# A change to a kernel

A Trainium2 kernel in Tile. Each change is traced through the code before it is run; then its result is given, and at the end why.

## The inputs

From the reference program:

~~~python
D_MODEL = 1024
BATCH = 1
SEQ = 256
DEPTH = 2
RWKV_HEADS = 8
RWKV_HEAD_DIM = 64
RWKV_WIDTH = RWKV_HEADS * RWKV_HEAD_DIM
DECAY_LORA = 64
AAA_LORA = 64
GATE_LORA = 128
RWKV_GN_EPS = 64e-5
RWKV_COLS = 3 * RWKV_WIDTH + DECAY_LORA + AAA_LORA + GATE_LORA
CONF_WIDTH = 256
CONF_CONV_WIDTH = 31
CONF_COLS = 2 * CONF_WIDTH
SHORT_WIDTH = 256
SHORT_CONV_WIDTH = 3
SHORT_COLS = 3 * SHORT_WIDTH
N_BRANCHES = 3
GATE_COLS = N_BRANCHES * D_MODEL
IN_COLS = RWKV_COLS + CONF_COLS + SHORT_COLS + GATE_COLS
D_FF = 2816
N_EXPERTS = 8
TOP_K = 2
EXPERT_FF = 2816
MOE_BLOCK = 256
LN_EPS = 1e-5
kernel_name = "hybrid_rwkv7_conformer_shortconv_moe_deepnorm"
~~~

The reference program's inputs, by name, type and shape:

~~~text
x: float32 [1, 256, 1024]
w_in: float32 [2, 1024, 6144]
rwkv_mu: float32 [2, 1792]
rwkv_w0: float32 [2, 512]
rwkv_w2: float32 [2, 64, 512]
rwkv_a0: float32 [2, 512]
rwkv_a2: float32 [2, 64, 512]
rwkv_g2: float32 [2, 128, 512]
rwkv_k_k: float32 [2, 512]
rwkv_k_a: float32 [2, 512]
rwkv_r_k: float32 [2, 8, 64]
rwkv_ln_g: float32 [2, 512]
rwkv_ln_b: float32 [2, 512]
rwkv_w_o: float32 [2, 512, 1024]
conf_dw: float32 [2, 31, 256]
conf_dw_b: float32 [2, 256]
conf_ln_g: float32 [2, 256]
conf_ln_b: float32 [2, 256]
conf_w_o: float32 [2, 256, 1024]
short_dw: float32 [2, 3, 256]
short_w_o: float32 [2, 256, 1024]
w_out: float32 [2, 1024, 1024]
ln1_g: float32 [2, 1024]
ln1_b: float32 [2, 1024]
ffn_w_gate: float32 [1, 1024, 2816]
ffn_w_up: float32 [1, 1024, 2816]
ffn_w_down: float32 [1, 2816, 1024]
moe_router: float32 [1, 1024, 8]
moe_w_gate: float32 [1, 8, 1024, 2816]
moe_w_up: float32 [1, 8, 1024, 2816]
moe_w_down: float32 [1, 8, 2816, 1024]
ln2_g: float32 [2, 1024]
ln2_b: float32 [2, 1024]
~~~

## The kernel

This version passes the check below. Parts that the changes do not touch are left out, as marked.

~~~python
import math
from contextlib import ExitStack
import numpy as np
import concourse.bass as bass
import concourse.bacc as bacc
import concourse.tile as tile
from concourse import mybir
from concourse.bass_utils import run_bass_kernel_spmd
F32 = mybir.dt.float32
F32R = mybir.dt.float32r
U32 = mybir.dt.uint32
I32 = mybir.dt.int32
AF = mybir.ActivationFunctionType
OP = mybir.AluOpType
AX = mybir.AxisListType
PSUM = bass.MemoryType.PSUM
D = 1024
T = 256
DEPTH = 2
NH = 8
CH = 4
FF = 2816
NE = 8
NJ = FF // 256
ALPHA = (2.0 * DEPTH) ** 0.25
# ... lines 26 to 43 left out
def pack(inp):
# ... lines 45 to 91 left out
    wst = np.stack(units)
# ... lines 93 to 104 left out
    lnp = np.stack([np.stack([f[n + "_g"][l], f[n + "_b"][l]]) for l in range(DEPTH) for n in ("ln1", "ln2")])
    router = f["moe_router"][0].reshape(8, 128, NE).transpose(1, 0, 2)
    arr = {
        "xtok": x.reshape(2, 128, D),
        "xT": x.T.reshape(8, 128, T).transpose(1, 0, 2),
        "wst": wst, "par": par, "lora": lora, "lnp": lnp, "router": router,
    }
    return {k: np.ascontiguousarray(v) for k, v in arr.items()}
class Net:
    A_TAGS = ("a", "Pi", "QR", "XV", "r", "k", "kk", "v", "RH")
    def __init__(self, ctx, tc, A, out, dbg=None, stop=None):
        self.ctx, self.tc, self.nc, self.A, self.out = ctx, tc, tc.nc, A, out
        self.dbg, self.stop = dbg or {}, stop
        nc = tc.nc
        self.unit = 0
        self.cst = ctx.enter_context(tc.tile_pool(name="cst", bufs=1))
        self.act = ctx.enter_context(tc.tile_pool(name="act", bufs=1))
        self.ring = ctx.enter_context(tc.tile_pool(name="ring", bufs=RING))
        self.hl = ctx.enter_context(tc.tile_pool(name="hl", bufs=HL))
        self.psA = ctx.enter_context(tc.tile_pool(name="psA", bufs=3, space=PSUM))
        self.psB = ctx.enter_context(tc.tile_pool(name="psB", bufs=5, space=PSUM))
        self.rings = [(self.ring, RING)]
        self.hls = [(self.hl, HL)]
        self.nhl = 0
    def dump(self, name, ap):
        if name in self.dbg:
            self.nc.sync.dma_start(self.dbg[name], ap)
    def pa(self):
        return self.psA.tile([128, 512], F32, name="pa")
    def pb(self):
        return self.psB.tile([128, 512], F32, name="pb")
    def fetch(self):
        pool = self.pick(self.rings, self.unit)
        raw = pool.tile([128, 2048], F32, name="raw")
        self.nc.sync.dma_start(raw, self.A["wst"][self.unit])
        self.unit += 1
        return raw
# ... lines 142 to 147 left out
    def split(self, src):
        pool = self.pick(self.hls, self.nhl)
        self.nhl += 1
        hi = pool.tile([128, 1024], F32R, name="hi")
        self.nc.scalar.copy(hi, src)
        lo = pool.tile([128, 1024], F32R, name="lo")
        self.nc.vector.tensor_sub(lo, src, hi)
        return hi, lo
    def halves(self):
        raw = self.fetch()
        for h in range(2):
            yield self.split(raw[:, h * 1024:(h + 1) * 1024])
    def mm3(self, out, lh, ll, rh, rl, start, stop):
        mm = self.nc.tensor.matmul
        mm(out, lhsT=lh, rhs=rh, start=start, stop=False)
        mm(out, lhsT=lh, rhs=rl, start=False, stop=False)
        mm(out, lhsT=ll, rhs=rh, start=False, stop=stop)
    def stt(self, out, a, s, b, op0=OP.mult, op1=OP.add):
        self.nc.vector.scalar_tensor_tensor(out, a, s, b, op0=op0, op1=op1)
    def hilo(self, pool, src, shape, name, bufs=None):
        hi = pool.tile(shape, F32R, name=name + "h", bufs=bufs)
        lo = pool.tile(shape, F32R, name=name + "l", bufs=bufs)
        self.nc.scalar.copy(hi, src)
        self.nc.vector.tensor_sub(lo, src, hi)
        return hi, lo
    def constants(self):
        with self.tc.tile_pool(name="tmpc", bufs=1, side="right") as tp:
            self.constants_(tp)
    def constants_(self, tp):
        nc, cst, A = self.nc, self.cst, self.A
        jp = tp.tile([128, 128], I32, name="jp")
        nc.gpsimd.iota(jp, pattern=[[1, 128]], base=0, channel_multiplier=-1)
# ... lines 180 to 186 stand in the diff
        nc.gpsimd.iota(si, pattern=[[0, 1]], base=0, channel_multiplier=1)
        tf = tp.tile([128, 128], F32, name="tf")
        nc.vector.tensor_copy(tf, ti)
        pf = tp.tile([128, 1], F32, name="pf")
        nc.vector.tensor_copy(pf, si)
        half = tp.tile([128, 1], F32, name="half")
        nc.vector.tensor_scalar(half, pf, 64.0, None, op0=OP.is_ge)
        sf = tp.tile([128, 1], F32, name="sf")
        self.stt(sf, half, -64.0, pf)
        mask = cst.tile([128, 128], F32, name="mask")
        self.mask = mask
        nc.vector.tensor_scalar(mask[:, 0:64], tf[:, 0:64], sf, None, op0=OP.is_gt)
        nc.vector.tensor_scalar(mask[:, 64:128], tf[:, 0:64], sf, None, op0=OP.is_ge)
        sb = tp.tile([128, 1], F32, name="sb")
        ci = tp.tile([128, 1], I32, name="ci")
        nc.vector.tensor_single_scalar(ci, si, 4, op=OP.logical_shift_right)
        nc.vector.tensor_single_scalar(ci, ci, 3, op=OP.bitwise_and)
        nc.vector.tensor_copy(sb, ci)
        tb = tp.tile([128, 64], F32, name="tb")
        tbi = tp.tile([128, 64], I32, name="tbi")
        nc.gpsimd.iota(tbi, pattern=[[1, 4], [0, 16]], base=0, channel_multiplier=0)
        nc.vector.tensor_copy(tb, tbi)
        m1 = cst.tile([128, 64], F32, name="m1")
        m2 = cst.tile([128, 64], F32, name="m2")
        s2 = tp.tile([128, 1], F32, name="s2")
        t2 = tp.tile([128, 64], F32, name="t2")
        nc.vector.tensor_scalar(s2, sb, 2.0, None, op0=OP.is_ge)
        nc.vector.tensor_scalar(t2, tb, 2.0, None, op0=OP.is_ge)
        nc.vector.tensor_scalar(m2, t2, s2, None, op0=OP.is_gt)
        nc.vector.tensor_scalar(m1, tb, sb, None, op0=OP.is_gt)
        nc.vector.tensor_sub(m1, m1, m2)
        self.m1, self.m2 = m1, m2
        self.od = cst.tile([128, 1], F32, name="od")
        nc.vector.tensor_single_scalar(ci, si, 1, op=OP.bitwise_and)
        nc.vector.tensor_copy(self.od, ci)
        self.ev = cst.tile([128, 1], F32, name="ev")
        nc.vector.tensor_scalar(self.ev, self.od, -1.0, 1.0, op0=OP.mult, op1=OP.add)
        self.nev = cst.tile([128, 1], F32, name="nev")
        nc.vector.tensor_scalar(self.nev, self.ev, -1.0, None, op0=OP.mult)
        eyei = tp.tile([128, 256], I32, name="eyei")
        nc.gpsimd.iota(eyei, pattern=[[1, 16], [-1, 16]], base=0, channel_multiplier=0)
        self.eye = cst.tile([128, 16, 16], F32, name="eye")
        nc.vector.tensor_scalar(self.eye.rearrange("p a b -> p (a b)"), eyei, 0.0, None, op0=OP.is_equal)
        self.bd = cst.tile([128, 128], F32, name="bd")
# ... lines 231 to 233 left out
        self.bdm = cst.tile([128, 128], F32, name="bdm")
        nc.vector.tensor_scalar(self.bdm, self.bd, 1.0 / 64.0, None, op0=OP.mult)
        self.hs = cst.tile([128, 4, 8], F32, name="hs")
# ... lines 237 to 240 left out
        self.hsm = cst.tile([128, 4, 8], F32, name="hsm")
        nc.vector.tensor_scalar(self.hsm, self.hs, 1.0 / 64.0, None, op0=OP.mult)
        pt = self.pb()
        self.hsT = cst.tile([8, 4, 128], F32, name="hsT")
        for i in range(4):
            nc.tensor.transpose(pt[0:8, i * 128:(i + 1) * 128], self.hs[:, i, :], self.ident)
        nc.scalar.copy(self.hsT.rearrange("p a b -> p (a b)"), pt[0:8, :])
        self.onc = cst.tile([128, 128], F32, name="onc")
        nc.vector.memset(self.onc, 1.0 / 256.0)
        self.rst = cst.tile([128, 256], F32, name="rst")
        nc.vector.memset(self.rst, 1.0)
        nc.vector.memset(self.rst.rearrange("p (c t) -> p c t", t=64)[:, :, 0:1], 0.0)
        self.Sbd = [cst.tile([128, 4, 2, 64], F32, name=f"Sbd{i}") for i in range(2)]
        for t in self.Sbd:
            nc.vector.memset(t, 0.0)
        self.eps = cst.tile([128, 2], F32, name="eps")
        nc.vector.memset(self.eps[:, 0:1], LN_EPS)
# ... lines 258 to 267 left out
    def load_x(self):
        nc, A = self.nc, self.A
        with self.tc.tile_pool(name="xin", bufs=1) as xp:
            xf = xp.tile([128, 8, T], F32, name="xf")
            nc.scalar.dma_start(xf, A["xT"])
            self.xTh = self.act.tile([128, 8, T], F32R, name="xTh")
            self.xTl = self.act.tile([128, 8, T], F32R, name="xTl")
# ... lines 275 to 284 left out
        ps = self.pa()
        for c, hl in enumerate(self.halves()):
            self.proj(ps[:, c * 256:(c + 1) * 256], hl)
        return ps
    def mixer(self, l):
        nc, tc = self.nc, self.tc
        W, WA_ = self.rwb, self.rw
        def t4(name, dt=F32, bufs=None):
            return (WA_ if name in self.A_TAGS else W).tile([128, 4, T], dt, name=name, bufs=bufs)
        lora = self.ring.tile([128, 2048], F32, name="raw")[:, 0:1024]
        nc.sync.dma_start(lora, self.A["lora"][l])
        dst = {"r": t4("r"), "k": t4("k"), "v": t4("v")}
# ... lines 297 to 299 left out
            t = W.tile([128, T], F32, name="sh", bufs=2)
# ... lines 301 to 306 left out
        Pi = t4("Pi")
        g = t4("g")
        def lora_part():
# ... lines 310 to 313 left out
            for i in range(0, 4, 2):
# ... lines 315 to 318 left out
                for j in range(2):
                    nc.scalar.activation(a[:, i + j], ps[:, j * T:(j + 1) * T], AF.Sigmoid,
                                         bias=self.p(l, "a0", i + j))
            for i in range(0, 4, 2):
# ... lines 323 to 326 left out
                for j in range(2):
                    nc.scalar.activation(sig[:, i + j], ps[:, j * T:(j + 1) * T], AF.Sigmoid,
                                         bias=self.p(l, "w0", i + j))
# ... lines 330 to 352 left out
        kk = t4("kk")
# ... lines 354 to 357 left out
        ps = self.pb()
# ... lines 359 to 363 left out
        QR = WA_.tile([128, 4, CH, 2, 64], F32, name="QR")
        BK = [W.tile([128, 4, 2, 64], F32, name="BK", bufs=5) for _ in range(CH)]
# ... lines 366 to 368 left out
            t = W.tile([128, T], F32, name="sh", bufs=2)
# ... lines 370 to 394 left out
        XV = WA_.tile([128, CH, NH, 64], F32, name="XV")
# ... lines 396 to 412 left out
        M = W.tile([128, 2, 2, NH, 128], F32, name="M")
# ... lines 414 to 423 left out
        for c in range(CH):
# ... lines 425 to 427 left out
            BKt.append(W.tile([128, NH, 64], F32, name="BK", bufs=5))
            nc.scalar.copy(BKt[c].rearrange("p h t -> p (h t)"), ps)
        self.dump(f"M{l}", M)
        y = WA_.tile([128, 16, 32], F32, name="kk")
        for q in range(4):
            par = 1 if q < 2 else 0
            src = M[32 * q:32 * q + 32, par].rearrange("p c h t -> p (c h) t")
            src = src[:, :, 32 * (q % 2):32 * (q % 2) + 32].rearrange("p s (b t) -> p t s b", b=2)
# ... lines 436 to 440 left out
        tmp = W.tile([128, 256], F32, name="tmpT")
# ... lines 442 to 446 left out
        TT = WA_.tile([128, 16, 64], F32, name="r")
# ... lines 448 to 450 left out
        for dstT, view in ((TT, "p t s -> p t s"), (TN, "p t s -> p s t")):
            E = WA_.tile([128, 16, 2, 16], F32, name="RH")
            src = Tm if dstT is TT else Tm.rearrange("p t s -> p s t")
# ... lines 454 to 477 left out
        U = W.tile([128, 16, 64], F32, name="tmp", bufs=2)
        for b, ps in enumerate(sysmm(LT[0], TN)):
# ... lines 480 to 486 left out
        U = W.tile([128, 16, 64], F32, name="tmp", bufs=2)
        for b, ps in enumerate(sysmm(LT[1], TN)):
# ... lines 489 to 496 left out
        for c in range(CH):
# ... lines 498 to 517 left out
            if c + 1 < CH:
# ... lines 519 to 524 left out
                pv = ps[:, 0:256].rearrange("p (a t) -> p a t", a=4)
# ... lines 526 to 556 left out
        ps = self.pb()
        for i in range(4):
            nc.tensor.matmul(ps[0:8, 0:T], lhsT=self.hsm[:, i], rhs=sq[:, i], start=i == 0, stop=i == 3)
        rs = W.tile([8, T], F32, name="d2")
# ... lines 561 to 581 left out
        self.xo = []
# ... lines 583 to 586 left out
    def fill(self, l):
        nc, tc = self.nc, self.tc
        self.ybc = self.act.tile([128, 8, T], F32, name="ybc")
        yc = self.act.tile([128, 8, T], F32, name="ga")
        with tc.tile_pool(name="fl", bufs=1) as W:
            u = W.tile([128, 2, T + 30], F32, name="u")
            nc.gpsimd.memset(u[:, :, 0:30], 0.0)
            for i, pair in enumerate(PROJ_B):
                ps = self.proj2()
                sg = W.tile([128, T], F32, name="sg", bufs=2)
# ... lines 597 to 601 left out
            for i, pair in enumerate(PROJ_C):
                ps = self.proj2()
                if i < 2:
                    sg = W.tile([128, T], F32, name="sg", bufs=2)
# ... lines 606 to 612 left out
            for n in range(8):
                ps = self.proj2()
                nc.scalar.activation(self.ybc[:, n], ps[:, 0:T], AF.Sigmoid)
                nc.scalar.activation(yc[:, n], ps[:, T:2 * T], AF.Sigmoid)
            self.ysh, self.ysl = self.hilo(W, sy, [128, 2, T], "ys")
            cv = W.tile([128, 2, T], F32, name="cv")
            for i in range(2):
                nc.vector.tensor_scalar(cv[:, i], u[:, i, 0:T], self.p(l, "dw", 31 * i), self.p(l, "dw_b", i),
                                        op0=OP.mult, op1=OP.add)
                for j in range(1, 31):
                    self.stt(cv[:, i], u[:, i, j:j + T], self.p(l, "dw", 31 * i + j), cv[:, i])
            ps = self.pa()
# ... lines 625 to 630 left out
            ps = self.pa()
            for i in range(2):
                nc.tensor.matmul(ps[:, 0:T], lhsT=self.onc, rhs=sq[:, i], start=i == 0, stop=i == 1)
            rs = W.tile([128, T], F32, name="sg", bufs=2)
            nc.scalar.activation(rs, ps[:, 0:T], AF.Sqrt, bias=self.eps[:, 0:1])
            nc.vector.reciprocal(rs, rs)
            for i in range(2):
                nc.vector.tensor_mul(cv[:, i], cv[:, i], rs)
                nc.vector.tensor_scalar(cv[:, i], cv[:, i], self.p(l, "cln_g", i), self.p(l, "cln_b", i),
                                        op0=OP.mult, op1=OP.add)
            nc.scalar.activation(sq, cv, AF.Sigmoid)
            nc.vector.tensor_mul(cv, cv, sq)
            self.dump(f"cv{l}", cv)
            self.ych, self.ycl = self.hilo(W, cv, [128, 2, T], "ys")
            for o, yh, yl in ((yc, self.ysh, self.ysl), (self.ybc, self.ych, self.ycl)):
                for hn, (hi, lo) in enumerate(self.halves()):
                    for n in range(0, 4, 2):
                        ps = self.pa()
                        for j in range(2):
                            for k in range(2):
                                s = slice(((n + j) * 2 + k) * 128, ((n + j) * 2 + k + 1) * 128)
                                self.mm3(ps[:, j * T:(j + 1) * T], hi[:, s], lo[:, s], yh[:, k], yl[:, k], k == 0, k == 1)
                        r = o[:, 4 * hn + n:4 * hn + n + 2].rearrange("p a t -> p (a t)")
                        nc.vector.tensor_mul(r, r, ps)
                        if o is self.ybc:
                            r2 = yc[:, 4 * hn + n:4 * hn + n + 2].rearrange("p a t -> p (a t)")
                            nc.vector.tensor_add(r, r, r2)
        self.ga = self.act.tile([128, 8, T], F32, name="ga")
        for n in range(4):
            ps = self.proj2()
            nc.scalar.activation(self.ga[:, 2 * n:2 * n + 2].rearrange("p a t -> p (a t)"), ps, AF.Sigmoid)
    def merge(self, l):
        nc = self.nc
        mh = self.rw.tile([128, 8, T], F32R, name="QR")
        ml = self.rw.tile([128, 8, T], F32R, name="XV")
        for g in range(2):
            raw = self.fetch()
            for hn in range(2):
                hi, lo = self.split(raw[:, hn * 1024:(hn + 1) * 1024])
                n = 4 * g + 2 * hn
                ps = self.pa()
                for j in range(2):
                    for k in range(4):
                        s = slice((j * 4 + k) * 128, (j * 4 + k + 1) * 128)
                        self.mm3(ps[:, j * T:(j + 1) * T], hi[:, s], lo[:, s], self.yah[:, k], self.yal[:, k],
                                 k == 0, k == 3)
                s = slice(n, n + 2)
                t = self.rw.tile([128, 2, T], F32, name="RH")
                nc.vector.tensor_mul(t, ps.rearrange("p (a t) -> p a t", a=2), self.ga[:, s])
                nc.vector.tensor_add(t, t, self.ybc[:, s])
                nc.scalar.copy(mh[:, s], t)
                nc.vector.tensor_sub(ml[:, s], t, mh[:, s])
        self.acc = [self.pb() for _ in range(4)]
        hl = []
        for u in range(4):
# ... lines 686 to 726 stand in the diff
                k = 4 * g + j
# ... lines 728 to 743 stand in the diff
            hl2 = W.tile([128, 2, T], F32R, name="hl2", bufs=3)
            for f in range(2):
                ps = self.proj2()
                sg = W.tile([128, T], F32, name="fs", bufs=2)
                nc.scalar.activation(sg, ps[:, 0:T], AF.Silu)
                nc.vector.tensor_mul(sg, sg, ps[:, T:2 * T])
                nc.scalar.copy(hh[:, f], sg)
                nc.vector.tensor_sub(hl2[:, f], sg, hh[:, f])
            todo.append((j, hh, hl2, list(self.halves())))
            if self.acc is None:
                self.acc = [self.pb() for _ in range(4)]
            if 1 <= j < NJ - 1:
# ... lines 756 to 846 stand in the diff
            for m in range(2):
                nc.tensor.transpose(ps[:, m * 128:(m + 1) * 128], oh[:, m, i * 128:(i + 1) * 128], self.identr)
            nc.scalar.copy(oht[:, i], ps[:, 0:T])
# ... lines 850 to 888 stand in the diff
                for u in range(2):
                    raw = self.fetch()
                    for h in range(2):
                        hi, lo = self.split(raw[:, h * 1024:(h + 1) * 1024])
                        for kk in range(2):
                            k = 4 * u + 2 * h + kk
                            s = slice(kk * 512, (kk + 1) * 512)
                            self.mm3(ps, got[0][e % 2][:, k], got[1][e % 2][:, k], hi[:, s], lo[:, s], k == 0, k == 7)
                sg = W.tile([128, 256], F32, name="fs", bufs=2)
# ... lines 898 to 904 stand in the diff
                    nc.tensor.transpose(pt[:, f * 128:(f + 1) * 128], sg[:, f * 128:(f + 1) * 128], self.ident)
                hh = W.tile([128, 2, 128], F32R, name="hh", bufs=2)
                hl2 = W.tile([128, 2, 128], F32R, name="hl2", bufs=2)
                pv = pt[:, 0:256].rearrange("p (a t) -> p a t", a=2)
                nc.scalar.copy(hh, pv)
# ... lines 910 to 986 stand in the diff
        self.load_x()
# ... lines 988 to 993 stand in the diff
                self.mixer(l)
            with tc.tile_pool(name=f"ring{l}", bufs=RING2, reuse_waits="tile") as R, \
# ... lines 996 to 1034 stand in the diff
    A, feed = {}, {}
    for k, v in arrays.items():
        feed[f"in_{k}"] = v
        A[k] = nc.dram_tensor(f"in_{k}", v.shape, mybir.dt.from_np(v.dtype), kind="ExternalInput").ap()
    out = nc.dram_tensor("out_0_dram", (2, 128, D), F32, kind="ExternalOutput").ap()
    with tile.TileContext(nc) as tc:
        with ExitStack() as ctx:
            Net(ctx, tc, A, out).run()
    r = run_bass_kernel_spmd(nc, [feed], core_ids=[0])
    return r.results[0]["out_0_dram"].reshape(1, T, D)
~~~

## The check

Each version is built for the chip and then run in the instruction-level simulator with its race detector on. The run must end, and the outputs must be finite and agree with the reference within bounds. A version can fail by a data race, a semaphore race, a deadlock, NaN or inf, wrong values, a read of memory that it has not written, or a refusal by the build. The simulator fills memory that was never written with NaN and refuses most reads of bytes that still belong to an earlier tile. Tile gives a tile its slot at its first write; tiles of one tag take their slots in the order in which the code first writes them, while other ready work may be reordered; a deadlock over slots is found when the kernel is built. The race detector takes semaphore waits and drains, with what follows from them, as order. Queue order serves between TensorE's matmuls and transposes, except in the row-tile case below; on another engine it does not order a compute instruction's write after an earlier compute instruction's read, whatever the distance. It also counts as data races, when nothing orders them, two engines on one PSUM bank and 32-partition quadrant, reads included; two matmuls from different row tiles of one tiling mode into one bank and quadrant; and two Pool instructions in which different Q7 cores both read or both write the same 16 partitions, the cores being counted from each operand's start partition. A wait on an engine's compute instruction covers its earlier compute instructions. Most reads of SBUF or PSUM bytes last written under another tensor's name are refused, padding included.

## Change 1, to the kernel above

~~~diff
--- before.py
+++ after.py
@@ -180,7 +180,7 @@
         self.ident = cst.tile([128, 128], F32, name="ident")
         nc.vector.tensor_scalar(self.ident, jp, 0.0, None, op0=OP.is_equal)
         self.upper = cst.tile([128, 128], F32, name="upper")
-        nc.vector.tensor_scalar(self.upper, jp, 0.0, None, op0=OP.is_gt)
+        nc.vector.tensor_scalar(self.upper, jp, 0.0, None, op0=OP.is_ge)
         ti = tp.tile([128, 128], I32, name="ti")
         nc.gpsimd.iota(ti, pattern=[[0, 2], [1, 64]], base=0, channel_multiplier=0)
         si = tp.tile([128, 1], I32, name="si")
@@ -686,41 +686,50 @@
             hl += list(self.halves())
             for k in (2 * u, 2 * u + 1):
                 self.out_mm(mh[:, k, 0:128], ml[:, k, 0:128], hl[k], 0, k, 7)
-        for k in range(8):
-            self.out_mm(mh[:, k, 128:256], ml[:, k, 128:256], hl[k], 1, k, 7)
-    def out_mm(self, lh, ll, hl, m, k, last):
         for n in range(2):
+            for k in range(8):
+                self.out_mm(mh[:, k, 128:256], ml[:, k, 128:256], hl[k], 1, k, 7, (n,))
+    def out_mm(self, lh, ll, hl, m, k, last, ns=(0, 1)):
+        for n in ns:
             s = slice(n * 512, (n + 1) * 512)
             self.mm3(self.acc[2 * m + n], lh, ll, hl[0][:, s], hl[1][:, s], k == 0, k == last)
     def ln_rows(self, idx, pool, names=("lnG", "lnB")):
         G = pool.tile([128, D], F32, name=names[0])
         B = pool.tile([128, D], F32, name=names[1])
-        for t, j in ((G, 0), (B, 1)):
-            row = self.A["lnp"][idx, j]
-            self.nc.gpsimd.dma_start(t, bass.AP(tensor=row.tensor, offset=row.offset, ap=[[0, 128], [1, D]]))
+        self.row_load(G, idx, 0)
+        self.row_load(B, idx, 1)
         return G, B
-    def norm(self, m, src, G, B, pool):
-        nc = self.nc
+    def row_load(self, t, idx, j):
+        row = self.A["lnp"][idx, j]
+        self.nc.gpsimd.dma_start(t, bass.AP(tensor=row.tensor, offset=row.offset, ap=[[0, 128], [1, D]]))
+    def norm(self, m, src, G, B):
+        nc, cst = self.nc, self.cst
         x = self.xt[m]
+        st = cst.tile([128, 2, 6], F32, name="st", bufs=2)
         for n in range(2):
             s = slice(n * 512, (n + 1) * 512)
-            self.stt(x[:, s], self.xo[m][:, s], ALPHA, src[n])
-        st = pool.tile([128, 2, 6], F32, name="st", bufs=2)
+            if src is not None:
+                self.stt(x[:, s], self.xo[m][:, s], ALPHA, src[n])
+            nc.vector.bn_stats(st[:, n], x[:, s])
+        mv = cst.tile([128, 2], F32, name="mv", bufs=2)
+        nc.vector.bn_aggr(mv, st)
+        rs = cst.tile([128, 1], F32, name="rs", bufs=2)
+        nc.scalar.activation(rs, mv[:, 1:2], AF.Sqrt, bias=self.eps[:, 0:1])
         for n in range(2):
-            nc.vector.bn_stats(st[:, n], x[:, n * 512:(n + 1) * 512])
-        mv = pool.tile([128, 2], F32, name="mv", bufs=2)
-        nc.vector.bn_aggr(mv, st)
-        rs = pool.tile([128, 1], F32, name="rs", bufs=2)
-        nc.scalar.activation(rs, mv[:, 1:2], AF.Sqrt, bias=self.eps[:, 0:1])
+            s = slice(n * 512, (n + 1) * 512)
+            self.stt(x[:, s], x[:, s], mv[:, 0:1], G[:, s], OP.subtract, OP.mult)
         nc.vector.reciprocal(rs, rs)
-        nc.vector.tensor_scalar(x, x, mv[:, 0:1], rs, op0=OP.subtract, op1=OP.mult)
-        nc.vector.tensor_mul(x, x, G)
-        nc.vector.tensor_add(x, x, B)
-    def to_T(self, m):
+        for n in range(2):
+            s = slice(n * 512, (n + 1) * 512)
+            self.stt(x[:, s], x[:, s], rs, B[:, s])
+    def to_T(self, m, dst=None):
         nc = self.nc
-        if m == 0:
-            self.xTh = self.act.tile([128, 8, T], F32R, name="xTh")
-            self.xTl = self.act.tile([128, 8, T], F32R, name="xTl")
+        if dst is None:
+            if m == 0:
+                self.xTh = self.act.tile([128, 8, T], F32R, name="xTh")
+                self.xTl = self.act.tile([128, 8, T], F32R, name="xTl")
+            c = slice(m * 128, (m + 1) * 128)
+            dst = self.xTh[:, :, c], self.xTl[:, :, c]
         for g in range(2):
             ps = self.pa()
             for j in range(4):
@@ -728,16 +737,15 @@
                 nc.tensor.transpose(ps[:, j * 128:(j + 1) * 128], self.xt[m][:, k * 128:(k + 1) * 128], self.ident)
             pv = ps.rearrange("p (a t) -> p a t", a=4)
             s = slice(4 * g, 4 * g + 4)
-            c = slice(m * 128, (m + 1) * 128)
-            nc.scalar.copy(self.xTh[:, s, c], pv)
-            nc.vector.tensor_sub(self.xTl[:, s, c], pv, self.xTh[:, s, c])
+            nc.scalar.copy(dst[0][:, s], pv)
+            nc.vector.tensor_sub(dst[1][:, s], pv, dst[0][:, s])
     def ffn(self, l, W):
         nc = self.nc
         self.acc = None
-        def down(m, j, hh, hl2, wd):
+        def down(m, j, hh, hl2, wd, ns=(0, 1)):
             for f in range(2):
                 s = slice(m * 128, (m + 1) * 128)
-                self.out_mm(hh[:, f, s], hl2[:, f, s], wd[f], m, 2 * j + f, 2 * NJ - 1)
+                self.out_mm(hh[:, f, s], hl2[:, f, s], wd[f], m, 2 * j + f, 2 * NJ - 1, ns)
         todo = []
         for j in range(NJ):
             hh = W.tile([128, 2, T], F32R, name="hh", bufs=3)
@@ -756,91 +764,102 @@
                 for m in range(2):
                     down(m, *todo[0])
                 todo.pop(0)
-        for m in range(2):
+        for t in todo:
+            down(0, *t)
+        for n in range(2):
             for t in todo:
-                down(m, *t)
-    def router(self, W):
-        nc = self.nc
-        tf = W.tile([128, 8, NE], F32, name="rt")
+                down(1, *t, (n,))
+    def route_consts(self):
+        nc, C = self.nc, self.cst
+        tf = C.tile([128, 8, NE], F32, name="rt")
         nc.gpsimd.dma_start(tf, self.A["router"])
-        rh, rl = self.hilo(W, tf, [128, 8, NE], "rt")
-        io8i = W.tile([128, NE], I32, name="io8i")
-        nc.gpsimd.iota(io8i, pattern=[[1, NE]], base=0, channel_multiplier=0)
-        io8 = W.tile([128, NE], F32, name="io8")
-        nc.vector.tensor_copy(io8, io8i)
-        sel = W.tile([128, 2, NE], F32, name="sel")
-        wt = self.wt = W.tile([128, 2, NE], F32, name="wt")
-        for m in range(2):
-            c = slice(m * 128, (m + 1) * 128)
-            ps = self.pa()
-            for k in range(8):
-                self.mm3(ps[:, 0:NE], self.xTh[:, k, c], self.xTl[:, k, c], rh[:, k], rl[:, k], k == 0, k == 7)
-            lg = W.tile([128, NE], F32, name="lg", bufs=2)
-            nc.vector.tensor_copy(lg, ps[:, 0:NE])
-            top = W.tile([128, 8], F32, name="top", bufs=2)
-            nc.vector.max(top, lg)
-            idx = W.tile([128, 8], U32, name="idx", bufs=2)
-            nc.vector.max_index(idx, top, lg)
-            xf = W.tile([128, 2], F32, name="idxf", bufs=2)
-            nc.vector.tensor_copy(xf, idx[:, 0:2])
-            ex = W.tile([128, 4], F32, name="ex", bufs=2)
-            nc.vector.tensor_scalar(ex[:, 0:2], top[:, 0:2], top[:, 0:1], None, op0=OP.subtract)
-            nc.scalar.activation(ex[:, 0:2], ex[:, 0:2], AF.Exp)
-            nc.vector.tensor_add(ex[:, 2:3], ex[:, 0:1], ex[:, 1:2])
-            nc.vector.reciprocal(ex[:, 2:3], ex[:, 2:3])
-            nc.vector.tensor_scalar(ex[:, 0:2], ex[:, 0:2], ex[:, 2:3], None, op0=OP.mult)
-            oh = W.tile([128, 2, NE], F32, name="oh", bufs=2)
-            for j in range(2):
-                nc.vector.tensor_scalar(oh[:, j], io8, xf[:, j:j + 1], None, op0=OP.is_equal)
-            nc.vector.tensor_add(sel[:, m], oh[:, 0], oh[:, 1])
-            nc.vector.tensor_scalar(wt[:, m], oh[:, 0], ex[:, 0:1], None, op0=OP.mult)
-            self.stt(wt[:, m], oh[:, 1], ex[:, 1:2], wt[:, m])
-        ones = W.tile([128, 128], F32, name="ones")
-        nc.vector.memset(ones, 1.0)
-        pos = self.pos = W.tile([128, 2, NE], F32, name="pos")
-        for m in range(2):
-            ps = self.pa()
-            if m:
-                nc.tensor.matmul(ps[:, 0:NE], lhsT=ones, rhs=sel[:, 0], start=True, stop=False)
-            nc.tensor.matmul(ps[:, 0:NE], lhsT=self.upper, rhs=sel[:, m], start=m == 0, stop=True)
-            nc.vector.tensor_scalar(pos[:, m], ps[:, 0:NE], 1.0, None, op0=OP.add)
-        nc.vector.tensor_mul(pos, pos, sel)
-        nc.vector.tensor_scalar(pos, pos, -1.0, None, op0=OP.add)
+        self.rt = C.tile([128, 8, 2, NE], F32R, name="rthl")
+        nc.scalar.copy(self.rt[:, :, 0], tf)
+        nc.vector.tensor_sub(self.rt[:, :, 1], tf, self.rt[:, :, 0])
+        it = C.tile([128, 128], I32, name="it")
+        nc.gpsimd.iota(it, pattern=[[1, 128]], base=0, channel_multiplier=0)
+        self.io8 = C.tile([128, NE], F32, name="io8")
+        nc.vector.tensor_copy(self.io8, it[:, 0:NE])
+        self.slot = C.tile([128, 128], F32, name="slot")
+        nc.vector.tensor_scalar(self.slot, it, 1.0, None, op0=OP.add)
+        self.ones = C.tile([128, 128], F32, name="ones")
+        nc.vector.memset(self.ones, 1.0)
+        self.identr = C.tile([128, 128], F32R, name="identr")
+        nc.vector.tensor_copy(self.identr, self.ident)
+        self.sel = C.tile([128, 2, NE], F32, name="sel")
+        self.pos = C.tile([128, 2, NE], F32, name="pos")
+        self.wt = C.tile([128, 2, NE], F32, name="wt")
+        self.top = C.tile([128, 2, 8], F32, name="top")
+        self.oh8 = C.tile([128, 2, 2, NE], F32, name="oh8")
+        self.lg = C.tile([128, 2, NE], F32, name="lg")
+        self.xkh = self.xkl = None
+    def route(self, m, xh, xl):
+        nc, C = self.nc, self.cst
+        ps = self.pa()
+        for k in range(8):
+            r = self.rt[:, k].rearrange("p a e -> p (a e)")
+            nc.tensor.matmul(ps[:, 0:2 * NE], lhsT=xh[:, k], rhs=r, start=k == 0, stop=False)
+            nc.tensor.matmul(ps[:, 0:2 * NE], lhsT=xl[:, k], rhs=r, start=False, stop=k == 7)
+        nc.vector.tensor_reduce(self.lg[:, m], ps[:, 0:2 * NE].rearrange("p (a e) -> p e a", a=2), axis=AX.X, op=OP.add)
+        nc.vector.max(self.top[:, m], self.lg[:, m])
+        idx = C.tile([128, 8], U32, name="idx", bufs=2)
+        nc.vector.max_index(idx, self.top[:, m], self.lg[:, m])
+        xf = C.tile([128, 2], F32, name="idxf", bufs=2)
+        nc.vector.tensor_copy(xf, idx[:, 0:2])
+        for j in range(2):
+            nc.vector.tensor_scalar(self.oh8[:, m, j], self.io8, xf[:, j:j + 1], None, op0=OP.is_equal)
+        nc.vector.tensor_add(self.sel[:, m], self.oh8[:, m, 0], self.oh8[:, m, 1])
+        ps = self.pa()
+        if m:
+            nc.tensor.matmul(ps[:, 0:NE], lhsT=self.ones, rhs=self.sel[:, 0], start=True, stop=False)
+        nc.tensor.matmul(ps[:, 0:NE], lhsT=self.upper, rhs=self.sel[:, m], start=m == 0, stop=True)
+        nc.vector.tensor_mul(self.pos[:, m], ps[:, 0:NE], self.sel[:, m])
+    def weights(self):
+        nc, C = self.nc, self.cst
         ps = self.pa()
         for m in range(2):
-            nc.tensor.matmul(ps[:, 0:NE], lhsT=ones, rhs=sel[:, m], start=m == 0, stop=m == 1)
-        most = W.tile([128, 1], F32, name="most")
+            nc.tensor.matmul(ps[:, 0:NE], lhsT=self.ones, rhs=self.sel[:, m], start=m == 0, stop=m == 1)
+        most = C.tile([128, 1], F32, name="most")
         nc.vector.tensor_reduce(most, ps[:, 0:NE], axis=AX.X, op=OP.max)
-        self.most = W.tile([128, 1], I32, name="mosti")
+        self.most = C.tile([128, 1], I32, name="mosti")
         nc.vector.tensor_copy(self.most, most)
-        slot = self.slot = W.tile([128, 128], F32, name="slot")
-        sli = W.tile([128, 128], I32, name="sli")
-        nc.gpsimd.iota(sli, pattern=[[1, 128]], base=0, channel_multiplier=0)
-        nc.vector.tensor_copy(slot, sli)
-        self.identr = W.tile([128, 128], F32R, name="identr")
-        nc.vector.tensor_copy(self.identr, self.ident)
-        self.dump("pos", pos)
-        self.dump("wt", wt)
+        ex = C.tile([128, 2, 2], F32, name="ex")
+        for m in range(2):
+            nc.vector.tensor_scalar(ex[:, m], self.top[:, m, 0:2], self.top[:, m, 0:1], None, op0=OP.subtract)
+        nc.scalar.activation(ex, ex, AF.Exp)
+        den = C.tile([128, 2], F32, name="den")
+        nc.vector.tensor_add(den, ex[:, :, 0], ex[:, :, 1])
+        nc.vector.reciprocal(den, den)
+        for m in range(2):
+            nc.vector.tensor_scalar(ex[:, m], ex[:, m], den[:, m:m + 1], None, op0=OP.mult)
+            nc.vector.tensor_scalar(self.wt[:, m], self.oh8[:, m, 0], ex[:, m, 0:1], None, op0=OP.mult)
+            self.stt(self.wt[:, m], self.oh8[:, m, 1], ex[:, m, 1:2], self.wt[:, m])
+        self.dump("pos", self.pos)
+        self.dump("wt", self.wt)
     def gather(self, es, W):
         nc = self.nc
         n = len(es)
         oh = W.tile([128, 2, n * 128], F32R, name="ohm", bufs=2)
-        for i, e in enumerate(es):
-            for m in range(2):
+        for m in range(2):
+            for i, e in enumerate(es):
                 nc.vector.tensor_scalar(oh[:, m, i * 128:(i + 1) * 128], self.slot, self.pos[:, m, e:e + 1], None,
                                         op0=OP.is_equal)
         xeh = [W.tile([128, 8, 128], F32R, name="xeh", bufs=3) for _ in es]
         xel = [W.tile([128, 8, 128], F32R, name="xel", bufs=3) for _ in es]
-        for k in range(8):
+        for kp in range(4):
             ps = self.pa()
-            for m in range(2):
+            for kk in range(2):
+                k = 2 * kp + kk
                 s = slice(k * 128, (k + 1) * 128)
-                nc.tensor.matmul(ps[:, 0:n * 128], lhsT=self.xkh[:, m, s], rhs=oh[:, m], start=m == 0, stop=False)
-                nc.tensor.matmul(ps[:, 0:n * 128], lhsT=self.xkl[:, m, s], rhs=oh[:, m], start=False, stop=m == 1)
+                o = ps[:, kk * 256:kk * 256 + n * 128]
+                for m in range(2):
+                    nc.tensor.matmul(o, lhsT=self.xkh[:, m, s], rhs=oh[:, m], start=m == 0, stop=False)
+                    nc.tensor.matmul(o, lhsT=self.xkl[:, m, s], rhs=oh[:, m], start=False, stop=m == 1)
+            pv = ps.rearrange("p (k i t) -> p k i t", k=2, t=128)
             for i in range(n):
-                r = ps[:, i * 128:(i + 1) * 128]
-                nc.scalar.copy(xeh[i][:, k], r)
-                nc.vector.tensor_sub(xel[i][:, k], r, xeh[i][:, k])
+                q = slice(2 * kp, 2 * kp + 2)
+                nc.scalar.copy(xeh[i][:, q], pv[:, :, i])
+                nc.vector.tensor_sub(xel[i][:, q], pv[:, :, i], xeh[i][:, q])
         oht = W.tile([128, n, T], F32R, name="oht", bufs=2)
         for i in range(n):
             ps = self.psA.tile([128, 512], F32R, name="pa")
@@ -850,39 +869,36 @@
         return xeh, xel, oht
     def moe(self, W):
         nc = self.nc
-        self.xkh = self.act.tile([128, 2, D], F32R, name="xTh")
-        self.xkl = self.act.tile([128, 2, D], F32R, name="xTl")
-        for m in range(2):
-            nc.scalar.copy(self.xkh[:, m], self.xt[m])
-            nc.vector.tensor_sub(self.xkl[:, m], self.xt[m], self.xkh[:, m])
-        acc = self.act.tile([128, 2, D], F32, name="ybc")
-        nc.gpsimd.memset(acc, 0.0)
-        self.macc = acc
+        acc = self.macc
         got = None
         pend = None
-        def down(j, hh, hl2, wd, Y):
+        def down(j, hh, hl2, wd, Y, ns=(0, 1)):
             for f in range(2):
-                for n in range(2):
+                for n in ns:
                     s = slice(n * 512, (n + 1) * 512)
                     self.mm3(Y[n], hh[:, f], hl2[:, f], wd[f][0][:, s], wd[f][1][:, s], j == 0 and f == 0,
                              j == NJ - 1 and f == 1)
-        def scatter(e, Y, oht):
-            yh = W.tile([128, D], F32R, name="yh", bufs=1)
-            yl = W.tile([128, D], F32R, name="yl", bufs=1)
-            for n in range(2):
+        def scatter(e, Y, oht, ns=(0, 1)):
+            for n in ns:
                 s = slice(n * 512, (n + 1) * 512)
-                nc.scalar.copy(yh[:, s], Y[n])
-                nc.vector.tensor_sub(yl[:, s], Y[n], yh[:, s])
-            for m in range(2):
-                for n in range(2):
-                    s = slice(n * 512, (n + 1) * 512)
+                yh = W.tile([128, 512], F32R, name="yh", bufs=2)
+                yl = W.tile([128, 512], F32R, name="yl", bufs=2)
+                nc.scalar.copy(yh, Y[n])
+                nc.vector.tensor_sub(yl, Y[n], yh)
+                for m in range(2):
                     ps = self.pb()
-                    nc.tensor.matmul(ps, lhsT=oht[:, m * 128:(m + 1) * 128], rhs=yh[:, s], start=True, stop=False)
-                    nc.tensor.matmul(ps, lhsT=oht[:, m * 128:(m + 1) * 128], rhs=yl[:, s], start=False, stop=True)
+                    nc.tensor.matmul(ps, lhsT=oht[:, m * 128:(m + 1) * 128], rhs=yh, start=True, stop=False)
+                    nc.tensor.matmul(ps, lhsT=oht[:, m * 128:(m + 1) * 128], rhs=yl, start=False, stop=True)
                     self.stt(acc[:, m, s], ps, self.wt[:, m, e:e + 1], acc[:, m, s])
         for e in range(NE):
             if e % 2 == 0:
                 got = self.gather((e, e + 1), W)
+            if e == 0:
+                self.weights()
+                for m in range(2):
+                    nc.scalar.mul(acc[:, m], self.xt[m], ALPHA)
+            if e == NE // 2:
+                self.spill(W)
             Y = None
             for j in range(NJ):
                 ps = self.pa()
@@ -898,7 +914,8 @@
                 nc.scalar.activation(sg, ps[:, 0:256], AF.Silu)
                 nc.vector.tensor_mul(sg, sg, ps[:, 256:512])
                 wd = list(self.halves())
-                if pend is not None:
+                last = e == NE - 1 and j == NJ - 1
+                if pend is not None and not last:
                     pend()
                 pt = self.pb()
                 for f in range(2):
@@ -910,77 +927,80 @@
                 nc.vector.tensor_sub(hl2, pv, hh)
                 if Y is None:
                     Y = [self.pb(), self.pb()]
-                def pend(j=j, hh=hh, hl2=hl2, wd=wd, Y=Y, e=e, oht=got[2][:, e % 2]):
-                    down(j, hh, hl2, wd, Y)
+                before = pend
+                def pend(ns=(0, 1), j=j, hh=hh, hl2=hl2, wd=wd, Y=Y, e=e, oht=got[2][:, e % 2]):
+                    down(j, hh, hl2, wd, Y, ns)
                     if j == NJ - 1:
-                        scatter(e, Y, oht)
-        pend()
-    def spill(self):
-        nc, tc = self.nc, self.tc
+                        scatter(e, Y, oht, ns)
+        for n in range(2):
+            before((n,))
+            pend((n,))
+    def spill(self, W):
+        nc, tc, K = self.nc, self.tc, self.cst
         most = nc.values_load(self.most[0:1, 0:1], min_val=0, max_val=T)
-        base = self.unit - 3 * NJ * NE
+        base = self.unit - 3 * NJ * (NE // 2)
         wst = self.A["wst"]
         with tc.If(most > 128):
-            with tc.tile_pool(name="sp", bufs=1) as W:
-                pos = W.tile([128, 2, NE], F32, name="pos")
-                wt = W.tile([128, 2, NE], F32, name="wt")
-                nc.vector.tensor_scalar(pos, self.pos, -128.0, None, op0=OP.add)
-                nc.vector.tensor_copy(wt, self.wt)
-                with tc.For_i(0, NE, 1) as e:
-                    oh = W.tile([128, 2, 128], F32, name="oh")
-                    xe = W.tile([128, 8, 128], F32, name="xe")
-                    oht = W.tile([128, T], F32, name="oht")
-                    ya = W.tile([128, D], F32, name="ya")
-                    nc.vector.memset(ya, 0.0)
-                    for m in range(2):
-                        nc.vector.tensor_scalar(oh[:, m], self.slot, pos[:, m, 0:1], None, op0=OP.is_equal)
-                    for k in range(8):
-                        ps = self.pa()
-                        for m in range(2):
-                            nc.tensor.matmul(ps[:, 0:128], lhsT=self.xo[m][:, k * 128:(k + 1) * 128], rhs=oh[:, m],
-                                             start=m == 0, stop=m == 1)
-                        nc.scalar.copy(xe[:, k], ps[:, 0:128])
+            pos = K.tile([128, 2, NE], F32, name="spos")
+            wt = K.tile([128, 2, NE], F32, name="swt")
+            nc.vector.tensor_scalar(pos, self.pos, -128.0, None, op0=OP.add)
+            nc.vector.tensor_copy(wt, self.wt)
+            with tc.For_i(0, NE, 1) as e:
+                oh = W.tile([128, 2, 128], F32R, name="ohm", bufs=2)
+                xe = W.tile([128, 8, 128], F32, name="xeh", bufs=3)
+                oht = W.tile([128, T], F32, name="oht", bufs=2)
+                ya = W.tile([128, D], F32, name="xel", bufs=3)
+                nc.vector.memset(ya, 0.0)
+                for m in range(2):
+                    nc.vector.tensor_scalar(oh[:, m], self.slot, pos[:, m, 0:1], None, op0=OP.is_equal)
+                for k in range(8):
                     ps = self.pa()
                     for m in range(2):
-                        nc.tensor.transpose(ps[:, m * 128:(m + 1) * 128], oh[:, m], self.ident)
-                    nc.scalar.copy(oht, ps[:, 0:T])
-                    for j in range(NJ):
-                        ps = self.pa()
-                        raw = []
-                        for u in range(3):
-                            r = W.tile([128, 2048], F32, name="sraw", bufs=3)
-                            src = wst[bass.ds(e * (3 * NJ) + (base + 3 * j + u), 1)]
-                            nc.sync.dma_start(r, src.rearrange("a p c -> p (a c)"))
-                            raw.append(r)
-                        for k in range(8):
-                            u, kk = divmod(k, 4)
-                            nc.tensor.matmul(ps, lhsT=xe[:, k], rhs=raw[u][:, kk * 512:(kk + 1) * 512],
-                                             start=k == 0, stop=k == 7)
-                        sg = W.tile([128, 256], F32, name="sfs")
-                        nc.scalar.activation(sg, ps[:, 0:256], AF.Silu)
-                        nc.vector.tensor_mul(sg, sg, ps[:, 256:512])
+                        s = slice(k * 128, (k + 1) * 128)
+                        nc.tensor.matmul(ps[:, 0:128], lhsT=self.xkh[:, m, s], rhs=oh[:, m], start=m == 0, stop=False)
+                        nc.tensor.matmul(ps[:, 0:128], lhsT=self.xkl[:, m, s], rhs=oh[:, m], start=False, stop=m == 1)
+                    nc.scalar.copy(xe[:, k], ps[:, 0:128])
+                ps = self.psA.tile([128, 512], F32R, name="pa")
+                for m in range(2):
+                    nc.tensor.transpose(ps[:, m * 128:(m + 1) * 128], oh[:, m], self.identr)
+                nc.scalar.copy(oht, ps[:, 0:T])
+                for j in range(NJ):
+                    ps = self.pa()
+                    raw = []
+                    for u in range(3):
+                        r = self.ring.tile([128, 2048], F32, name="raw")
+                        src = wst[bass.ds(e * (3 * NJ) + (base + 3 * j + u), 1)]
+                        nc.sync.dma_start(r, src.rearrange("a p c -> p (a c)"))
+                        raw.append(r)
+                    for k in range(8):
+                        u, kk = divmod(k, 4)
+                        nc.tensor.matmul(ps, lhsT=xe[:, k], rhs=raw[u][:, kk * 512:(kk + 1) * 512],
+                                         start=k == 0, stop=k == 7)
+                    sg = W.tile([128, 256], F32, name="fs", bufs=2)
+                    nc.scalar.activation(sg, ps[:, 0:256], AF.Silu)
+                    nc.vector.tensor_mul(sg, sg, ps[:, 256:512])
+                    pt = self.pb()
+                    for f in range(2):
+                        nc.tensor.transpose(pt[:, f * 128:(f + 1) * 128], sg[:, f * 128:(f + 1) * 128], self.ident)
+                    h = W.tile([128, 2, 128], F32, name="hh", bufs=2)
+                    nc.scalar.copy(h.rearrange("p f t -> p (f t)"), pt[:, 0:256])
+                    for n in range(2):
                         pt = self.pb()
                         for f in range(2):
-                            nc.tensor.transpose(pt[:, f * 128:(f + 1) * 128], sg[:, f * 128:(f + 1) * 128], self.ident)
-                        h = W.tile([128, 2, 128], F32, name="sh")
-                        nc.scalar.copy(h.rearrange("p f t -> p (f t)"), pt[:, 0:256])
-                        for n in range(2):
-                            pt = self.pb()
-                            for f in range(2):
-                                nc.tensor.matmul(pt, lhsT=h[:, f],
-                                                 rhs=raw[2][:, f * 1024 + n * 512:f * 1024 + (n + 1) * 512],
-                                                 start=f == 0, stop=f == 1)
-                            nc.vector.tensor_add(ya[:, n * 512:(n + 1) * 512], pt, ya[:, n * 512:(n + 1) * 512])
-                    for m in range(2):
-                        for n in range(2):
-                            s = slice(n * 512, (n + 1) * 512)
-                            ps = self.pb()
-                            nc.tensor.matmul(ps, lhsT=oht[:, m * 128:(m + 1) * 128], rhs=ya[:, s], start=True, stop=True)
-                            self.stt(self.macc[:, m, s], ps, wt[:, m, 0:1], self.macc[:, m, s])
-                    for t in (pos, wt):
-                        tmp = W.tile([128, 2, NE - 1], F32, name="rot")
-                        nc.vector.tensor_copy(tmp, t[:, :, 1:NE])
-                        nc.vector.tensor_copy(t[:, :, 0:NE - 1], tmp)
+                            nc.tensor.matmul(pt, lhsT=h[:, f],
+                                             rhs=raw[2][:, f * 1024 + n * 512:f * 1024 + (n + 1) * 512],
+                                             start=f == 0, stop=f == 1)
+                        nc.vector.tensor_add(ya[:, n * 512:(n + 1) * 512], pt, ya[:, n * 512:(n + 1) * 512])
+                for m in range(2):
+                    for n in range(2):
+                        s = slice(n * 512, (n + 1) * 512)
+                        ps = self.pb()
+                        nc.tensor.matmul(ps, lhsT=oht[:, m * 128:(m + 1) * 128], rhs=ya[:, s], start=True, stop=True)
+                        self.stt(self.macc[:, m, s], ps, wt[:, m, 0:1], self.macc[:, m, s])
+                for t in (pos, wt):
+                    tmp = K.tile([128, 2, NE - 1], F32, name="rot")
+                    nc.vector.tensor_copy(tmp, t[:, :, 1:NE])
+                    nc.vector.tensor_copy(t[:, :, 0:NE - 1], tmp)
     def run(self):
         nc, tc = self.nc, self.tc
         self.constants()
@@ -988,6 +1008,7 @@
         dram = self.ctx.enter_context(tc.tile_pool(name="dram", bufs=1, space=bass.MemoryType.DRAM))
         self.xsave = dram.tile([2, 128, D], F32, name="xsave")
         for l in range(DEPTH):
+            moe = l % 2
             rw = ExitStack()
             self.rw = W = rw.enter_context(tc.tile_pool(name=f"rw{l}", bufs=1, side="right", reuse_waits="tile"))
             with tc.tile_pool(name=f"rwb{l}", bufs=1, reuse_waits="tile") as self.rwb:
@@ -996,39 +1017,52 @@
                     tc.tile_pool(name=f"hl{l}", bufs=HL2, reuse_waits="tile") as H:
                 self.rings.append((R, RING2))
                 self.hls.append((H, HL2))
+                if moe:
+                    self.route_consts()
                 self.merge(l)
                 G, B = self.ln_rows(2 * l, W, ("kk", "v"))
                 x = self.act.tile([128, 2, D], F32, name="ga")
                 self.xt = [x[:, m] for m in range(2)]
+                if moe:
+                    self.macc = self.act.tile([128, 2, D], F32, name="ybc")
+                    kh, kl = [self.act.tile([128, 2, D], F32R, name=n) for n in ("xTh", "xTl")]
                 for m in range(2):
-                    self.norm(m, [self.acc[2 * m], self.acc[2 * m + 1]], G, B, W)
-                    self.to_T(m)
+                    self.norm(m, [self.acc[2 * m], self.acc[2 * m + 1]], G, B)
+                    if not moe:
+                        self.to_T(m)
+                    else:
+                        xT = [W.tile([128, 8, 128], F32R, name=n) for n in (("a", "Pi"), ("r", "k"))[m]]
+                        self.to_T(m, xT)
+                        nc.scalar.copy(kh[:, m], self.xt[m])
+                        nc.vector.tensor_sub(kl[:, m], self.xt[m], kh[:, m])
+                        self.route(m, *xT)
                 self.dump(f"x1{l}0", self.xt[0])
                 rw.close()
                 self.xo = self.xt
-                K = self.ctx.enter_context(tc.tile_pool(name="keep", bufs=1, side="right", reuse_waits="tile")) if l % 2 else None
                 with tc.tile_pool(name=f"ffn{l}", bufs=1, side="right", reuse_waits="tile") as W:
-                    if l % 2 == 0:
+                    if not moe:
+                        G, B = self.ln_rows(2 * l + 1, W)
                         self.ffn(l, W)
                         src = [[self.acc[2 * m], self.acc[2 * m + 1]] for m in range(2)]
+                        for m in range(2):
+                            self.norm(m, src[m], G, B)
+                            self.to_T(m)
+                            nc.gpsimd.dma_start(self.xsave[m], self.xt[m])
                     else:
-                        self.router(K)
+                        self.xkh, self.xkl = kh, kl
                         self.moe(W)
-                        src = [[self.macc[:, m, 0:512], self.macc[:, m, 512:1024]] for m in range(2)]
+                        gb = self.act.tile([128, 2, D], F32, name="ga")
+                        self.row_load(gb[:, 0], 2 * l + 1, 0)
+                        self.row_load(gb[:, 1], 2 * l + 1, 1)
+                        self.xt = [self.macc[:, m] for m in range(2)]
+                        for m in range(2):
+                            self.norm(m, None, gb[:, 0], gb[:, 1])
+                            for n, q in enumerate((nc.sync, nc.scalar)):
+                                s = slice(n * 512, (n + 1) * 512)
+                                q.dma_start(self.out[m][:, s], self.xt[m][:, s])
+                    self.dump(f"x2{l}0", self.xt[0])
                 self.rings.pop()
                 self.hls.pop()
-            if l % 2:
-                self.spill()
-            with tc.tile_pool(name=f"ln{l}", bufs=1, side="right", reuse_waits="tile") as W:
-                G, B = self.ln_rows(2 * l + 1, W)
-                for m in range(2):
-                    self.norm(m, src[m], G, B, W)
-                    if l + 1 < DEPTH:
-                        self.to_T(m)
-                        nc.gpsimd.dma_start(self.xsave[m], self.xt[m])
-                    else:
-                        nc.sync.dma_start(self.out[m], self.xt[m])
-                self.dump(f"x2{l}0", self.xt[0])
 def kernel(**inputs):
     arrays = pack(inputs)
     nc = bacc.Bacc("TRN2", target_bir_lowering=False, num_devices=1)
~~~

### Trace

1. Hunks in order.
- `upper` goes from `is_gt` to `is_ge`.
- `merge`, `out_mm`: m=1 loops n outside k, on `acc[2]`, `acc[3]`.
- `norm`: `st`, `mv`, `rs` move to `cst`, `src` is optional, new algebra.
- `to_T` takes `dst`. The `ffn` tail is split by n.
- `router` becomes `route_consts`, `route`, `weights`, all tiles in `cst`; `pos` and `slot` are 1-based.
- `gather`: two k per `pa` bank.
- `moe`: `yh`/`yl` become [128,512] with bufs=2; `acc` is seeded with ALPHA·x; `spill(W)` is called at e==4; the tail is split by n.
- `spill`: reuses tags `ohm`, `xeh`, `oht`, `xel`, `fs`, `hh`, `raw`, `pa`, `pb`; new `base`.
- `run`: `macc`, `kh`, `kl` are created before the first norm; `gb` takes tag `ga`; output goes out in four DMAs.

2. Positions. `jp[p,j] = j-p`, so `upper[p,j] = 1` for p<=j, and `upper.T @ sel` is an inclusive count. Times `sel` it gives 1..count for chosen tokens and 0 otherwise. `slot` is `it + 1.0` = 1..128, so 0 matches nothing. In `spill`, `pos - 128` maps 129..256 to 1..128. No other use of `upper` is printed. The indexing is consistent.

3. `merge` and `ffn` groups. For m=1, n=0 runs k=0..7 into `acc[2]`, start at k=0, stop at 7; n=1 does the same into `acc[3]`. All eight `hl` halves were already live at the start of the old m=1 loop. In `ffn`, `todo` ends as j=9,10; each bank receives k=18..21 once, stop at 21 = 2·11-1. Each accumulator has its own bank.

4. `norm`. ((x-mean)·G)·rs + B equals the old expression. The Sqrt writes `rs`, and the reciprocal follows before the last `stt` reads it. Four norm calls... eight in total rotate two slots of `st`/`mv`/`rs`, each dead at the end of its call. With `src=None`, x is `macc`, which holds ALPHA·x plus the experts; that is the old sum.

5. `route`. `r` is [128,16] = hi|lo; the group sums (xh+xl)·(hi|lo), and the reduce over `a` adds both halves. `tensor_reduce` has one PSUM input. `sel[:,0]` is written in `route(0)` before `route(1)` reads it. `kh`/`kl` take tags `xTh`/`xTl` (bufs=1); the earlier tiles are last read by `proj2` in `fill`, and `to_T(m, xT)` writes tags `a`,`Pi`,`r`,`k` instead. `macc` (tag `ybc`) is first written at e==0, after `merge` last read `ybc`. Those slots are free in time.

6. `gather` bank sharing. kk=0 writes columns 0:256 and kk=1 writes 256:512 of one bank, each with `start=m == 0`. Does the second start spoil the first group? The Trainium skill, PSUM — Partial Sum Buffer, states that `first_mm` clears the bits of the bank and not the data, and that matmuls complete in program order. The kk=0 group has issued all four matmuls before kk=1 starts, and nothing adds to 0:256 afterwards. `pv[:, :, i]` is column k·256+i·128+t, which matches `o`. This is safe.

7. What is live when `spill(W)` is called. At e==4 the order is `got = self.gather((4, 5), W)`, then `self.spill(W)`. `pend` is still the closure of e=3, j=10: it runs only at `if pend is not None and not last: pend()` in e=4, j=0, after the `If` block. Tile schedules an `If` as a discrete unit, so nothing written after it can run inside it. Every tile whose last reader has to follow the block keeps its slot throughout the block.

8. Tag `oht`, bufs=2. `gather((0,1))` takes slot A, `gather((2,3))` slot B. The first is released by `scatter(1, ...)`, which runs at e=2, j=0, so `gather((4,5))` reuses A. At the spill: slot B is held by `oht=got[2][:, e % 2]` of e=3, read by `scatter(3, Y, oht)` after the block. Slot A is held for e=4 and e=5, also after the block. Inside the block, `oht = W.tile([128, T], F32, name="oht", bufs=2)` has the same pool and tag, and is first written by `nc.scalar.copy(oht, ps[:, 0:T])`. Can it get a slot? Both holders are released only by readers that come after the block, and the block cannot end before this write. Could the gather's own write of slot A move behind the block? Tiles of one tag are first written in code order, so it precedes the spill's. The wait is a cycle. The branch is traced and given slots at build time whatever `most` turns out to be.

9. The other shared tags at that point.
- `xeh`, `xel` (bufs=3): the pair for e=4,5 is live; the tiles of e=2,3 were last read in e=3, j=10. One slot is free for `xe` and one for `ya`.
- `ohm` (2): dead after the gather's transposes.
- `hh` (2): `hh` of e=3, j=10 is live; one slot is free, and each `h` dies within its j.
- `fs` (2): both dead.
- `pb` (5): `Y` of e=3 holds two banks, three remain; each `pt` dies in turn.
- `raw`: three live together from `self.ring`; `RING` is defined in lines left out. `wd` holds `hl` tiles, not `raw`.
Only `oht` runs out.

10. `base`. Each j fetches two units plus one in `halves()`, 33 per expert. At e==4, units for e=0..3 have been fetched: 132 = 3·11·4. `base` is therefore the first unit of expert 0. `most` and `wt` come from `weights()` at e==0, and `acc` is seeded there, all before the spill.

11. Tail of `moe`. At e=7, j=10 `pend()` is skipped; `before` is the j=9 closure. `hh` and `hl2` have j=9 and j=10 live, two of two. For `hl`: j=9's `wd` (two halves) stays live while j=10 passes four halves and adds two, a peak of four held; `HL`, `HL2` are left out. `pb`: `Y` two, `pt` one, scatter two in turn. For each n, j=9 then j=10 accumulate into `Y[n]`, stop at j=10, f=1, and the scatter follows. `yh`/`yl` use two slots for n=0,1.

12. `gb` takes tag `ga` after x's last read, `nc.scalar.mul(acc[:, m], self.xt[m], ALPHA)`; the spill now reads `xkh`/`xkl`. The four output DMAs write disjoint ranges of `out`. `cst` grows by roughly 3 KiB and `yh`/`yl` stay at 8 KiB; the SBUF total cannot be formed from the printed lines.

13. Weighing. Steps 2 to 6 and 10 to 12 close. Step 8 leaves one fault that holds on every schedule: the spill's `oht` needs a third slot of a two-slot tag whose holders are last read after the `If`. It does not depend on the data and would be met while building. A refusal for space or for the new float32r operands is possible earlier, but no printed line shows one. The forecast is a deadlock over the `oht` slots, found by the build.

Verdict before the run: it deadlocks (chance of passing: 10 in 100).

### Result

The version deadlocked.

~~~text
DeadlockException: Deadlock detected!
Tile raw_12169 (needed by I-12170, InstDMACopy from kernel.py::139) is waiting for a slot of tag 'raw' (without tag= or offset=, a tile's tag is its name) of pool 'ring1' (bufs=2); all of that tag's slots are held by raw_12037, raw_12062.
Tile oht_11495 (needed by I-11476, BassTileConditionalBlock from kernel.py::943) is waiting for a slot of tag 'oht' (without tag= or offset=, a tile's tag is its name) of pool 'ffn1' (bufs=2); all of that tag's slots are held by oht_11453, oht_9637.
If the tiles on a line above must be live at the same time, raise bufs= for their tag or give some of them another tag.
  line 1074, in kernel: with tile.TileContext(nc) as tc:
~~~

## Trying a fix

Step 8 found this: `oht_11495`, needed by the conditional block I-11476, wants a slot of `oht` in `ffn1` (bufs=2), held by `oht_9637` and `oht_11453`. `raw_12169` on the other line likely waits behind that block. The spill needs a slot free throughout it.

~~~diff
--- before.py
+++ after.py
@@ -949,5 +949,5 @@
                 oh = W.tile([128, 2, 128], F32R, name="ohm", bufs=2)
                 xe = W.tile([128, 8, 128], F32, name="xeh", bufs=3)
-                oht = W.tile([128, T], F32, name="oht", bufs=2)
+                oht = W.tile([128, T], F32, name="yh", bufs=2)
                 ya = W.tile([128, D], F32, name="xel", bufs=3)
                 nc.vector.memset(ya, 0.0)
~~~

Both `yh` slots are dead at the block: `scatter(2, ...)` ran at e=3, j=0, and `scatter(3, ...)` writes `yh` only afterwards. The spill's 1 KiB tile fits a 2 KiB slot, so no space is added. The `ring` tag needs three slots inside the block, and `RING` is left out. A deadlock hidden behind this one, a refusal of the new float32r operands, or wrong values remain possible, but the printed counts of the other tags close. Chance of passing: 77 in 100.

The patched version deadlocked.

~~~text
DeadlockException: Deadlock detected!
Tile raw_12169 (needed by I-12170, InstDMACopy from kernel.py::139) is waiting for a slot of tag 'raw' (without tag= or offset=, a tile's tag is its name) of pool 'ring1' (bufs=2); all of that tag's slots are held by raw_12037, raw_12062.
Tile pb_11570 (needed by I-11476, BassTileConditionalBlock from kernel.py::943) is waiting for a slot of tag 'pb' (without tag= or offset=, a tile's tag is its name) of pool 'psB' (bufs=5); only 2 of that tag's slots are held (by pb_10620, pb_10621), but this control-flow block can't start until as many are free as its body uses.
If the tiles on a line above must be live at the same time, raise bufs= for their tag or give some of them another tag.
  line 1074, in kernel: with tile.TileContext(nc) as tc:
~~~

### A second try, on top of the first

The `oht` line is gone, so the first cause held and its patch cured it; a second shortage now shows. I-11476 cannot start until `psB` has as many `pb` slots free as its body uses. The body writes 33 `pb` tiles per pass of `NJ`, plus four, and so likely counts all five. `pb_10620` and `pb_10621` are likely `Y` of e=3, held because the e=3, j=10 `pend` runs only in e=4, j=0 and its `yh` tiles now come after the spill's `oht` on that tag. Tag `hh` has the same slip: the body rotates two slots. Step 9 counted one slot as enough. The early `spill(W)` call is part of the cause. `psA` and `psB` already take eight banks, so `bufs` cannot grow. The repair tried here is to run the pending `down` and `scatter` before the block and clear `pend`.

~~~diff
--- before.py
+++ after.py
@@ -899,4 +899,6 @@
                     nc.scalar.mul(acc[:, m], self.xt[m], ALPHA)
             if e == NE // 2:
+                pend()
+                pend = None
                 self.spill(W)
             Y = None
~~~

The flushed closure ends `Y`, `hh` and the `yh` tiles of e=3 before the block, so `pb`, `hh`, `fs` and `yh` are wholly free. Tags `xeh` and `xel` keep one free slot each, which is what the body uses. The guard `pend is not None` skips e=4, j=0, and the tail still sees two closures. Every group runs once. Risks are the left-out `RING` and a value or operand fault not yet reached; no printed count points to one. Chance of passing: 80 in 100.

The patched version passed the check.

The run confirms, in the simulator (the patched version was not run on a chip), that both edits together cure the shortages. The flush gives up the overlap of e=3's last `down` and `scatter` with e=4, j=0. It also frees a slot of `oht`, so the `yh` edit may be redundant. The `yh` edit alone still deadlocked, and the flush was not tested alone. The first try's "the printed counts of the other tags close" proved false.

## Why change 1 failed

Two rules decide the case, both from the messages. Tiles that must be live together may not outnumber their tag's bufs. A control-flow block, moreover, cannot start until as many slots of each tag are free as the tiles first written in its body use, so a tag whose every slot those tiles would rotate through must be wholly free. Counting one slot for tiles that die in turn is too weak for it.

Before the change, `spill()` ran after `moe`, whose closing `pend()` had already ended the last expert's tiles, and its SBUF tiles came from its own pool `sp`. The body drew on `pb` then too, but no reader of `Y` stood after the block.

On a chip. The build stops while the instructions are being ordered, so no program exists and nothing reaches a chip.

The trace in hindsight. Step 8 holds and decided the first message. Step 9 counted slots tile by tile, while the second message, of the first try's version, asks for as many free `pb` slots as the body uses, with two held. The wait of `raw` in `ring1` showed in both deadlocks and is gone with them, so it was likely downstream. Step 12 puts the growth of `cst` at roughly 3 KiB; the printed tiles sum to about 3.6 KiB per partition before padding. Step 9 rested on the left-out `RING`, step 11 on `HL` and `HL2`. The patched version keeps the spill's draw on `self.ring`, that tail, the float32r operands and the `cst` growth, and passes, which settles those doubts of steps 9 and 11 to 13 for the simulator.

To carry over. When a control-flow block such as `tc.If` uses pool tags that the code around it uses too, count for each tag the slots held by tiles read after the block, deferred closures such as `pend` included. Add the slots that the body's own tiles use, all of them where they rotate through the tag, and compare the total with `bufs`. Where the total is too large, deferred closures that hold the slots can be run before the block.
